# A change to a kernel

A Trainium2 kernel in raw Bass. Each change is traced through the code before it is run; then its result is given, and at the end why.

## The inputs

From the reference program:

~~~python
D_MODEL = 1024
BATCH = 1
SEQ = 512
DEPTH = 1
CONV_WIDTH = D_MODEL // 2
CONV_KERNEL = 31
N_HEADS = 8
HEAD_DIM = 64
ATT_WIDTH = N_HEADS * HEAD_DIM
N_BRANCH = 2
D_FF = -(-8 * D_MODEL // (3 * 256)) * 256
IN_COLS = 2 * CONV_WIDTH + 3 * ATT_WIDTH + N_BRANCH * D_MODEL
Q_BLOCK = 128
EPS = 1e-6
FOX_HEADS = 8
FOX_WIDTH = FOX_HEADS * HEAD_DIM
DIFF_HEADS = 4
DIFF_QK_DIM = 64
DIFF_V_DIM = 2 * DIFF_QK_DIM
DIFF_WIDTH = DIFF_HEADS * DIFF_V_DIM
MIX_WIDTH = FOX_WIDTH + DIFF_WIDTH
D_FF_2 = ((8 * D_MODEL + 767) // 768) * 256
BLOCK_Q = 128
NEG_INF = -1e30
SPLIT_SIZES = (
    FOX_WIDTH,
    FOX_WIDTH,
    FOX_WIDTH,
    FOX_HEADS,
    2 * DIFF_HEADS * DIFF_QK_DIM,
    2 * DIFF_HEADS * DIFF_QK_DIM,
    DIFF_WIDTH,
)
IN_WIDTH = sum(SPLIT_SIZES)
_drawn_inputs = setup_inputs
def setup_inputs(seed=0):
    out = dict(first_inputs(seed))
    for name, value in second_inputs(seed + 1).items():
        if name != "x":
            out[name + "_2"] = value
    return out
def setup_inputs(seed=0):
    import zlib
    import numpy as np
    out = dict(_drawn_inputs(seed))
    spreads = {}
    factors = {'pre_mix_g': 4.247,
     'post_mix_g': 4.002,
     'pre_ffn_g': 4.256,
     'post_ffn_g': 5.415,
     'conv_b': 4.513,
     'conv_ln_g': 7.31,
     'conv_ln_b': 7.859,
     'mix_norm_g_2': 4.346,
     'lambda_q1_2': 200.0,
     'lambda_k1_2': 4.554,
     'lambda_q2_2': 84.72,
     'lambda_k2_2': 23.272,
     'diff_norm_g_2': 24.225,
     'ffn_norm_g_2': 5.349,
     'final_norm_g_2': 23.182}
    for name, (base, spread) in spreads.items():
        noise = np.random.default_rng([zlib.crc32(name.encode()), seed]).standard_normal(out[name].shape)
        drawn = base * np.exp(spread * noise) if base else spread * noise
        out[name] = __import__('jax').numpy.asarray(drawn.astype(out[name].dtype))
    for name, factor in factors.items():
        out[name] = (out[name] * factor).astype(out[name].dtype)
    return out
~~~

## The kernel

This version passes the check below. Parts that the changes do not touch are left out, as marked.

~~~python
from contextlib import ExitStack
import concourse.bass as bass
from concourse import mybir
P = 128
D = 1024
SEQ = 512
KT = D // P
NB = SEQ // P
HEADS = 8
HD = 64
CT = 512 // P
TAPS = 31
PAD = TAPS - 1
FT = 2816 // P
DH = 4
EPS = 1e-6
# ... lines 17 to 19 left out
MEAN_MAX = 2.65845e36
# ... lines 21 to 24 left out
WIDE = P * NB * (NB + 1) // 2
# ... lines 26 to 30 left out
TOK = SEQ // 2
UNIT_AT, UNIT_W = (1, 3, 5, 0), (2, 2, 2, 1)
UNITS = [(0, 0), (0, 1), (0, 2)]
# ... lines 34 to 70 left out
def build(nc, t):
# ... lines 72 to 74 left out
    with ctx:
        top = [(nc.sbuf_base + 63) // 64 * 64]
        def place(name, shape, dt, at=None):
            size = 2 if dt == bf16 else 4
            for s in shape[1:]:
                size *= s
            if at is None:
                at = top[0]
                top[0] += (size + 63) // 64 * 64
            assert at + size <= 229376, name
            return nc.alloc_sbuf_tensor_at(name, shape, dt, offset=at)
        K = 1024
        x_at = top[0]
        x = place("x", [P, KT, SEQ], f32)
        gate_c = place("gate_c", [P, KT, SEQ], f32, at=x_at)
        h_at = top[0]
        h_hi = place("h_hi", [P, KT, SEQ], f32r)
        h_lo = place("h_lo", [P, KT, SEQ], f32r)
# ... lines 93 to 100 stand in the diff
        cols = place("cols", [P, NCOLS], f32)
        mod = place("mod", [P, 48], f32)
        gain = place("gain", [P, 4, KT], f32)
        ones_d = place("ones_d", [P, P], f32)
        ones_v = place("ones_v", [P, P], f32)
        ident = place("ident", [P, P], f32)
# ... lines 107 to 110 left out
        negones = place("negones", [P, P], f32r)
        qk_scale = place("qk_scale", [P, 2], f32)
        eps = place("eps", [P, 1], f32)
        mod_b = place("mod_b", [P, KT], f32)
# ... lines 115 to 120 stand in the diff
        acc = place("acc", [P, SEQ], f32)
        rstd = place("rstd", [P, SEQ], f32)
        sb_a = place("sb_a", [P, WIDE], f32, at=t_at)
        prob_f = [place(f"prob_f{i}", [P, WIDE], f32, at=t_at + 5 * K * i) for i in range(2)]
        c_all = place("c_all", [P, D], f32)
        A0 = top[0]
        ada0 = place("ada0", [P, FIRST_ADA, D], f32, at=A0)
# ... lines 128 to 131 left out
        v_hi = place("v_hi", [P, NB, SEQ], f32r, at=A0 + 32 * K)
        v_lo = place("v_lo", [P, NB, SEQ], f32r, at=A0 + 40 * K)
# ... lines 134 to 159 left out
        v2_hi = place("v2_hi", [P, NB, SEQ], f32r, at=A0 + 48 * K)
        v2_lo = place("v2_lo", [P, NB, SEQ], f32r, at=A0 + 56 * K)
        v3_hi = place("v3_hi", [P, NB, SEQ], f32r, at=A0 + 64 * K)
        v3_lo = place("v3_lo", [P, NB, SEQ], f32r, at=A0 + 72 * K)
# ... lines 164 to 168 left out
        slope = place("slope", [P, DH, P], f32r, at=A0 + 98 * K)
# ... lines 170 to 173 left out
        ps = ctx.enter_context(nc.psum_tensor("ps", [P, 8, SEQ], f32))
        def sem(name):
            return ctx.enter_context(nc.semaphore(name))
# ... lines 177 to 219 left out
        s_done, s_max, s_exp, p_ready, t_done = (sem("s_done"), sem("s_max"), sem("s_exp"), sem("p_ready"),
                                                 sem("t_done"))
        pt_hi_s, pt_ready, po_done, po_hi, po_ready = (sem("pt_hi_s"), sem("pt_ready"), sem("po_done"), sem("po_hi"),
                                                       sem("po_ready"))
        flog_b, flog_ln, fc_ready = sem("flog_b"), sem("flog_ln"), sem("fc_ready")
        lam_dot, lam_exp = sem("lam_dot"), sem("lam_exp")
# ... lines 226 to 231 stand in the diff
        QK = [0, 4, 1, 5, 2, 6, 3, 7]
        QK2_AT = [0, 1, 3, 4, 5, 6, 7, 8]
        K3_AT = [8, 9, 10, 11, 4, 5, 6, 7]
# ... lines 235 to 240 left out
        QK2_BANK = [3, 4, 5, 6, 7, 3, 4, 5, 6]
        V2_BANK = [7, 3, 4, 5]
        V3_BANK = [6, 7, 3, 4]
# ... lines 244 to 249 stand in the diff
        Q_AT = [0, 128, 384, 768]
        Q_BANK = [(0, 0), (0, 128), (1, 0), (2, 0)]
        def prob_of(n):
            return prob_f[n % 2] if n < HEADS else prob_d[n % 4]
        def weights_of(n):
            return n + 1 if n < HEADS else HEADS + (n - HEADS) // 2 + 1
        def v_last(name, tt):
            return (v_done[name], tt + 1) if tt < NB - 1 else (panel_used, FIRST[name] + 4)
# ... lines 258 to 265 left out
        def unit_count(s, j, part):
            return 4 * BY_SEVEN * s + UNIT_N[j, part] + 1
        def unit_part(p):
            s, n = UNIT[p]
            j, part = UNITS[n]
            return quad(j, UNIT_AT[part], UNIT_W[part]), SEQ * UNIT_W[part], 4 * BY_SEVEN * s + 4 * j + part + 1
# ... lines 272 to 278 left out
        def _(sp):
# ... lines 280 to 287 left out
            def pair_in(s, j):
                if j >= 2:
                    sp.wait_ge(unit_lo, unit_count(s, j - 2, 2))
                elif s == 1:
                    sp.wait_ge(po_done, HEADS + DH)
# ... lines 293 to 316 left out
        def _(pool):
            nc.gpsimd.memset(ones_d[:], 1.0 / D).then_inc(consts, 1)
            nc.gpsimd.memset(ones_v[:], 1.0 / P).then_inc(consts, 1)
            nc.gpsimd.memset(eps[:], EPS).then_inc(consts, 1)
            nc.gpsimd.memset(ident[:], 0.0).then_inc(consts, 1)
# ... lines 322 to 328 left out
            nc.gpsimd.affine_select(out=ident[:], in_=ident[:], compare_op=ALU.not_equal, fill=1.0, base=0,
# ... lines 330 to 337 left out
            nc.gpsimd.tensor_copy(ident_b[:], ident[:]).then_inc(consts, 1)
# ... lines 339 to 341 left out
            for k in range(KT):
                pool.wait_ge(ada_dots_done, 2 * k + 2)
                nc.gpsimd.tensor_scalar(gain[:, 0, k:k + 1], mod[:, KT + k:KT + k + 1], mod_b[:, k:k + 1],
                                        col("pre_mix_g", k), ALU.add, ALU.mult).then_inc(mod_ready, 1)
# ... lines 346 to 362 left out
        def _(act):
            seq, prepared = [0], [0]
            def link(ins):
                seq[0] += 1
                ins.then_inc(act_seq, 1)
                act.wait_ge(act_seq, seq[0])
            def tables(n):
                nc.scalar.add_instruction(mybir.InstLoadActFuncSet(name=f"I-{nc.next_id()}", act_func_set_id=n))
            def prepare(name, i):
                while prepared[0] <= min(FIRST[name] + i + AHEAD, N_PANELS - 1):
# ... lines 373 to 381 left out
                    nc.scalar.activation(w_hi[p % RING][:, 0:w], src, ACT.Copy).then_inc(hi_ready, 1)
# ... lines 383 to 389 left out
            def root(n):
# ... lines 391 to 394 left out
                nc.scalar.activation(rstd[:], ps[:, MS_BANK[n], :], ACT.Ln, bias=eps[:]).then_inc(ms_log, 1)
                act.wait_ge(ms_log, n)
                nc.scalar.activation(rstd[:], rstd[:], ACT.Exp, scale=-0.5).then_inc(rstd_ready, 1)
            def h_halves(n, shift_of=None, keep=False):
                for k in range(KT):
# ... lines 400 to 403 left out
                    else:
                        nc.scalar.activation(h_hi[:, k, :], t_buf[k % 2][:], ACT.Copy).then_inc(th_ready, 1)
# ... lines 406 to 408 left out
                    elif keep:
                        nc.scalar.activation(h_f[:, k, :], t_buf[k % 2][:], ACT.Copy).then_inc(hf_ready, 1)
# ... lines 411 to 414 left out
            def v_tiles(name, hi, banks):
                for tt in range(NB):
                    act.wait_ge(*v_last(name, tt))
                    nc.scalar.activation(hi[:, tt, :], ps[:, banks[tt], :], ACT.Copy).then_inc(hi_of[name], 1)
            def head_out(h, hi, ready, out):
                rows = slice(HD * (h % 2), HD * (h % 2) + HD)
                act.wait_ge(ready, h + 1)
                nc.scalar.activation(hi[rows, h // 2, :], ps[rows, 6, :], ACT.Copy).then_inc(out, 1)
# ... lines 423 to 444 left out
            def first_taps():
                act.wait_ge(u_ready, CT)
                for c in range(2, CT):
                    nc.scalar.activation(conv[:, c, :], u_pad[:, c, 0:SEQ], ACT.Identity,
                                         scale=col("conv_w", c * TAPS), bias=col("conv_b", c)).then_inc(tap_prod, 1)
            def products(n):
                for c, j in SUM_ORDER[tapped[0]:tapped[0] + n]:
                    if tapped[0] >= 3:
                        act.wait_ge(pool_tap, tapped[0] - 2)
                    nc.scalar.activation(tap_buf[tapped[0] % 3][:], u_pad[:, c, j:j + SEQ], ACT.Copy,
                                         scale=col("conv_w", c * TAPS + j)).then_inc(tap_prod, 1)
# ... lines 456 to 463 left out
            def soft(h):
# ... lines 465 to 472 left out
                nc.scalar.activation(sb_e[:], sb_e[:], ACT.Ln, bias=1.0).then_inc(z_exp, 1)
            def weight(h):
# ... lines 475 to 478 left out
                for c, lo, up in BY_KEY:
                    nc.scalar.activation(sb_a[:, lo:up], ps[:, zb + c, 0:up - lo], ACT.Exp).then_inc(a_exp, 1)
# ... lines 481 to 483 left out
                nc.scalar.activation(a_hi[:], sb_a[:], ACT.Copy).then_inc(a_hi_ready, 1)
            def gate_tile(i):
                used("gates", i)
                if i < KT:
                    nc.scalar.activation(gate_c[:, i, :], ps[:, GATE_BANK[i], :], ACT.Copy).then_inc(gate_out, 1)
# ... lines 489 to 513 left out
            for i in range(KT + 1, 2 * KT):
# ... lines 515 to 518 left out
                if i == 11:
                    for c in range(CT):
# ... lines 521 to 523 left out
                        nc.scalar.activation(sq[c % 2][:], conv[:, c, :], ACT.Square).then_inc(cv_sq, 1)
                if i == 12:
# ... lines 526 to 529 left out
                    nc.scalar.activation(rstd[:], rstd[:], ACT.Exp, scale=-0.5).then_inc(cv_rstd, 1)
                    for c in range(CT):
                        act.wait_ge(cv_aff, c + 1)
                        link(nc.scalar.activation(conv[:, c, :], conv[:, c, :], ACT.Silu, bias=col("conv_ln_b", c)))
                        nc.scalar.activation(cv_hi[:, c, :], conv[:, c, :], ACT.Copy).then_inc(cv_hi_s, 1)
# ... lines 535 to 539 left out
            for m in range(KT):
                prepare("merge", m + 1)
                act.wait_ge(mg_sum, m + 1)
                nc.scalar.activation(h_hi[:, m, :], t_buf[m % 2][:], ACT.Copy).then_inc(mg_hi, 1)
            act.wait_ge(mg_c, KT)
            nc.scalar.dma_start(x[:], t["x"]).then_inc(x_again, 16)
            def y_tiles(name, n, banks, y, last):
                for m in range(KT):
                    last(m)
                    act.wait_ge(sq_used, n * KT + m - 1)
                    nc.scalar.activation(sq[m % 2][:], ps[:, banks(m), :], ACT.Square).then_inc(sq_ready, 1)
                    nc.scalar.activation(y[:, m, :], ps[:, banks(m), :], ACT.Copy).then_inc(y_out[name], 1)
# ... lines 552 to 562 left out
            def ffn_in(s):
                name, seven = ("ffn_in1", "ffn_in2")[s], SEVENS[s]
                pairs0, units0 = BY_SEVEN * s, 4 * BY_SEVEN * s
                def split(i):
                    act.wait_ge(prod_of[name], i + 1)
                    nc.scalar.activation(act_hi[:, i, :], act_f[:, i, :], ACT.Copy).then_inc(act_hi_of[name], 1)
                def sum_hi(n):
                    act.wait_ge(s_made, 4 * s + n + 1)
                    nc.scalar.activation(s_hi[S_ORDER[n]][:], s_f[S_ORDER[n]][:], ACT.Copy).then_inc(s_hi_of, 1)
# ... lines 572 to 583 left out
                def copy_out(to, bank):
                    nc.scalar.activation(to, ps[:, bank, 0:TOK], ACT.Copy).then_inc(part_out, 1)
                def u3_out(j):
# ... lines 587 to 589 left out
                    copy_out(sq[1][:, 0:TOK], banks_of(j)[0])
# ... lines 591 to 596 left out
                nc.scalar.activation(s_hi["s3"], s_f["s3"][:], ACT.Copy).then_inc(s_hi_of, 1)
                for j in range(BY_SEVEN):
# ... lines 599 to 606 left out
                    copy_out(sq[0][:, 0:TOK], bank_a)
# ... lines 608 to 616 left out
                    copy_out(sq[1][:, TOK:SEQ], bank_b)
# ... lines 618 to 623 left out
                    copy_out(sq[0][:, TOK:SEQ], bank_a)
# ... lines 625 to 648 left out
            for k in range(KT):
                act.wait_ge(x_ready, KT + k + 1)
                square(4 * KT + k, sq[k % 2][:], x[:, k, :])
# ... lines 652 to 654 left out
            nc.scalar.activation(lam_s[:, 2:4], lam_s[:, 0:2], ACT.Exp).then_inc(lam_exp, 1)
            def flog_parts():
                act.wait_ge(flog_b, 1)
                link(nc.scalar.activation(t_buf[0][:], fc_f[:], ACT.Abs))
                link(nc.scalar.activation(t_buf[0][:], t_buf[0][:], ACT.Exp, scale=-1.0))
                nc.scalar.activation(t_buf[0][:], t_buf[0][:], ACT.Ln, bias=1.0).then_inc(flog_ln, 1)
# ... lines 661 to 667 left out
            def exps(n):
                for qb in range(NB):
                    bank, at = Q_BANK[qb]
                    w = P * (qb + 1)
                    act.wait_ge(s_max, NB * n + max(qb + 1, 2))
                    if qb == 0 and 2 <= n < HEADS:
                        act.wait_ge(t_done, weights_of(n - 2))
                    if qb == 0 and n == HEADS:
                        used("qk3", 7)
                    if qb == 0 and n >= HEADS + 4:
                        act.wait_ge(t_done, weights_of(n - 4))
                    nc.scalar.activation(prob_of(n)[:, Q_AT[qb]:Q_AT[qb] + w], ps[:, bank, at:at + w], ACT.Exp,
                                         bias=stat[:, n % 4, 0, qb:qb + 1],
                                         accum_out=stat[:, n % 4, 1, qb:qb + 1]).then_inc(s_exp, 1)
            def transposed(n):
# ... lines 683 to 685 left out
                for c, lo, up in BY_KEY:
                    nc.scalar.activation(pt_hi[:, lo:up], ps[:, 3 + c, 0:up - lo], ACT.Copy).then_inc(pt_hi_s, 1)
# ... lines 688 to 715 left out
            head_out(HEADS - 1, m_hi, po_done, po_hi)
            def square_head(h):
                act.wait_ge(dn_clamp, h + 1)
# ... lines 719 to 740 stand in the diff
                    prepare("wout_a", h + 2)
                    exps(HEADS + 2 * h + 5)
                if h:
                    hi_head(h - 1)
                square_head(h)
            root_head(DH - 1)
            hi_head(DH - 1)
            for m in range(KT):
# ... lines 749 to 751 left out
                square(5 * KT + m, sq[m % 2][:], x[:, m, :])
# ... lines 753 to 755 left out
            for m in range(KT):
# ... lines 757 to 759 left out
                square(6 * KT + m, sq[m % 2][:], x[:, m, :])
# ... lines 761 to 763 left out
        def _(dve):
            seq, taken, fed = [0], [0], [0]
            def link(ins):
                seq[0] += 1
                ins.then_inc(dve_seq, 1)
                dve.wait_ge(dve_seq, seq[0])
            def feed(name, i, dots=False):
                last = min(FIRST[name] + i + AHEAD, N_PANELS - 1)
                upto = ORDER_AT[last + 1] - 1 if dots else ORDER_AT[last]
                while taken[0] <= upto:
# ... lines 774 to 780 left out
                    elif what == "ada":
                        dve.wait_ge(raw_full[q % RAW], 16 * (q // RAW + 1))
                        nc.vector.scalar_tensor_tensor(out=raw[q % RAW][:], in0=raw[q % RAW][:], scalar=1.0,
                                                       in1=c_all[:], op0=ALU.mult, op1=ALU.mult,
# ... lines 785 to 802 left out
            def normalise(n, n_root, gain_of, shift_of=None, kept=None):
# ... lines 804 to 813 left out
                for k in range(KT):
# ... lines 815 to 818 left out
                    nc.vector.scalar_tensor_tensor(out=t_buf[k % 2][:], in0=x[:, k, :], scalar=gain_of(k),
                                                   in1=rstd[:], op0=ALU.mult, op1=ALU.mult).then_inc(t_ready, 1)
# ... lines 821 to 823 left out
            def add_normed(n, y, n_root, gain_of):
# ... lines 825 to 828 left out
                for k in range(KT):
                    if k >= 2:
                        dve.wait_ge(x_ready, KT * n + k - 1)
                    nc.vector.scalar_tensor_tensor(out=t_buf[k % 2][:], in0=y[:, k, :], scalar=gain_of(k),
                                                   in1=rstd[:], op0=ALU.mult, op1=ALU.mult).then_inc(yt_ready, 1)
# ... lines 834 to 836 left out
            def add_square(n):
# ... lines 838 to 840 left out
                nc.vector.tensor_tensor(acc[:], acc[:], sq[n % 2][:], ALU.add).then_inc(sq_used, 1)
            def taps(n):
                for c, j in TAP_ORDER[fed[0]:fed[0] + n]:
                    src = u_pad[:, c, j:j + SEQ]
                    if j == 0:
                        ins = nc.vector.tensor_scalar(conv[:, c, :], src, col("conv_w", c * TAPS), col("conv_b", c),
                                                      ALU.mult, ALU.add)
                    else:
                        dve.wait_ge(tap, TAP_N[c, j - 1] + 1)
                        ins = nc.vector.scalar_tensor_tensor(out=conv[:, c, :], in0=src,
                                                             scalar=col("conv_w", c * TAPS + j), in1=conv[:, c, :],
                                                             op0=ALU.mult, op1=ALU.add)
                    ins.then_inc(tap, 1)
                fed[0] = min(fed[0] + n, len(TAP_ORDER))
            def qk_lo_tile(name, i, bank, to, j, hi, lo, n):
                dve.wait_ge(hi_of[name], n)
                nc.vector.scalar_tensor_tensor(out=lo[:, to, :], in0=ps[:, bank, :], scalar=qk_scale[:, j:j + 1],
                                               in1=hi[:, to, :].bitcast(f32), op0=ALU.mult, op1=ALU.subtract)\
                    .then_inc(lo_of[name], 1)
            def v_tiles(name, hi, lo, banks):
                for tt in range(NB):
# ... lines 862 to 865 left out
            def ada_dot(i):
                dve.wait_ge(ada_in[i % KT], 32)
                nc.vector.scalar_tensor_tensor(out=ada0[:, i, :], in0=ada0[:, i, :], scalar=1.0, in1=c_all[:],
                                               op0=ALU.mult, op1=ALU.mult, accum_out=mod[:, i:i + 1])\
                    .then_inc(ada_dots_done, 1)
            def first_h(k):
# ... lines 872 to 874 left out
                nc.vector.scalar_tensor_tensor(out=t_buf[k % 2][:], in0=x[:, k, :], scalar=gain[:, 0, k:k + 1],
                                               in1=rstd[:], op0=ALU.mult, op1=ALU.mult).then_inc(t_ready, 1)
# ... lines 877 to 895 left out
            nc.vector.tensor_scalar(negones[:], ones_d[:], -float(D), None, ALU.mult).then_inc(tri_ready, 1)
            feed("glu", KT - 1)
            for c in range(CT):
                dve.wait_ge(glu_sig, c + 1)
                nc.vector.tensor_tensor(u_pad[:, c, PAD:PAD + SEQ], ps[:, 2 * c, :], t_buf[c % 2][:],
                                        ALU.mult).then_inc(u_ready, 1)
# ... lines 902 to 942 left out
            for i in range(KT + 1, 2 * KT):
# ... lines 944 to 952 left out
                if i == 13:
                    dve.wait_ge(cv_rstd, 1)
                    for c in range(CT):
                        nc.vector.scalar_tensor_tensor(out=conv[:, c, :], in0=conv[:, c, :],
                                                       scalar=col("conv_ln_g", c), in1=rstd[:], op0=ALU.mult,
                                                       op1=ALU.mult).then_inc(cv_aff, 1)
# ... lines 959 to 968 left out
            for m in range(KT):
# ... lines 970 to 974 left out
                nc.vector.tensor_tensor(sq[m % 2][:], ps[:, bank_a, :], gate_a[:, m, :], ALU.mult).then_inc(mg_a, 1)
# ... lines 976 to 979 left out
                nc.vector.tensor_tensor(t_buf[m % 2][:], t_buf[m % 2][:], sq[m % 2][:], ALU.add).then_inc(mg_sum, 1)
# ... lines 981 to 1000 left out
            def ffn_in(s):
# ... lines 1002 to 1027 left out
                for i in range(PLAIN):
# ... lines 1029 to 1038 left out
                    nc.vector.tensor_tensor(act_f[:, i, :], ps[:, 2 * i + 1, :], t_buf[i % 2][:], ALU.mult)\
# ... lines 1040 to 1045 left out
                def second_tokens(j):
                    dve.wait_ge(part_out, 4 * (pairs0 + j) + U3_OUT)
                    nc.vector.tensor_tensor(up[:, TOK:SEQ], sq[1][:, 0:TOK], sq[1][:, TOK:SEQ], ALU.add)\
                        .then_inc(part_sum, 1)
                def product(j):
                    dve.wait_ge(part_silu, 2 * (pairs0 + j) + SILU_C21)
                    dve.wait_ge(part_sum, 3 * (pairs0 + j) + C22)
                    nc.vector.tensor_tensor(act_f[:, PLAIN + j, :], up[:], t_buf[j % 2][:], ALU.mult)\
# ... lines 1054 to 1057 left out
                for j in range(BY_SEVEN):
# ... lines 1059 to 1079 left out
                    nc.vector.tensor_tensor(t_buf[j % 2][:, 0:TOK], ps[:, bank_c, 0:TOK], sq[0][:, 0:TOK], ALU.add)\
# ... lines 1081 to 1085 left out
                    nc.vector.tensor_tensor(up[:, 0:TOK], ps[:, bank_b, 0:TOK], sq[0][:, TOK:SEQ], ALU.add)\
# ... lines 1087 to 1097 left out
                link(nc.vector.memset(acc[:], 0.0))
# ... lines 1099 to 1107 left out
            link(nc.vector.tensor_tensor(mod[:, 40:48], mod[:, 40:48], col("ada_b", 40, KT), ALU.add))
            link(nc.vector.tensor_tensor(gain[:, 3, :], mod[:, 40:48], col("post_ffn_g", 0, KT), ALU.mult))
# ... lines 1110 to 1113 left out
            for i in range(2):
                nc.vector.scalar_tensor_tensor(out=lam4[:, 2 * i, :], in0=lam4[:, 2 * i, :], scalar=1.0,
                                               in1=lam4[:, 2 * i + 1, :], op0=ALU.mult, op1=ALU.mult,
                                               accum_out=lam_s[:, i:i + 1]).then_inc(lam_dot, 1)
            dve.wait_ge(lam_exp, 1)
            link(nc.vector.tensor_tensor(lam_s[:, 4:5], lam_s[:, 3:4], lam_s[:, 2:3], ALU.subtract))
            link(nc.vector.tensor_scalar(lam_s[:, 5:6], lam_s[:, 4:5], -LAM_INIT, None, ALU.add))
            link(nc.vector.tensor_scalar(lam_s[:, 6:7], col("diff_norm_g_2"), 1.0 - LAM_INIT, None, ALU.mult))
            def row_terms():
# ... lines 1123 to 1129 left out
                for h in range(DH):
                    nc.vector.tensor_scalar(slope[:, h, :], ones_d[:], D * 2.0 ** (-8.0 * (h + 1) / DH), None,
                                            ALU.mult).then_inc(sel_ready, 1)
            def flog_sums():
# ... lines 1134 to 1137 left out
                link(nc.vector.tensor_scalar(t_buf[1][:], fc_f[:], 0.0, None, ALU.min))
                dve.wait_ge(flog_ln, 1)
                link(nc.vector.tensor_tensor_scan(acc[:], t_buf[1][:], t_buf[0][:], 0.0, ALU.add, ALU.subtract))
                link(nc.vector.tensor_copy(fc_hl[0:32, :], acc[0:32, :]))
                link(nc.vector.tensor_tensor(sq[0][0:32, :], acc[0:32, :], fc_hl[0:32, :].bitcast(f32), ALU.subtract))
                nc.vector.tensor_copy(fc_hl[32:64, :], sq[0][0:32, :]).then_inc(fc_ready, 1)
                nc.vector.tensor_copy(fc_hl[64:96, :], acc[0:32, :]).then_inc(fc_ready, 1)
                nc.vector.tensor_copy(fc_hl[96:128, :], sq[0][0:32, :]).then_inc(fc_ready, 1)
# ... lines 1146 to 1154 left out
            def maxima(n):
                if n >= 4:
                    dve.wait_ge(p_ready, weights_of(n - 4))
                for qb in range(NB):
                    bank, at = Q_BANK[qb]
                    dve.wait_ge(s_done, NB * n + max(qb + 1, 2))
                    nc.vector.tensor_reduce(stat[:, n % 4, 0, qb:qb + 1], ps[:, bank, at:at + P * (qb + 1)],
                                            AX.X, ALU.max, negate=True).then_inc(s_max, 1)
            def fox_norm(n):
                dve.wait_ge(s_exp, NB * (n + 1))
                link(nc.vector.reciprocal(stat[:, n % 4, 2, :], stat[:, n % 4, 1, :]))
                for qb in range(NB):
                    part = prob_of(n)[:, Q_AT[qb]:Q_AT[qb] + P * (qb + 1)]
                    ins = nc.vector.tensor_scalar(part, part, stat[:, n % 4, 2, qb:qb + 1], None, ALU.mult)
                    if qb == NB - 1:
                        ins.then_inc(p_ready, 1)
            def low(n):
                for c, lo, up in BY_KEY:
                    dve.wait_ge(pt_hi_s, 3 * n + c + 1)
                    ins = nc.vector.tensor_tensor(pt_lo[:, lo:up], ps[:, 3 + c, 0:up - lo],
                                                  pt_hi[:, lo:up].bitcast(f32), ALU.subtract)
                    if c == 2:
# ... lines 1177 to 1200 stand in the diff
            maxima(0)
            feed("v2", 1)
            fox_norm(0)
            feed("v2", 2)
# ... lines 1205 to 1230 left out
            head_lo(HEADS - 1, m_hi, m_lo, po_hi, po_ready)
            def clamp_head(h):
                dve.wait_ge(dn_o, h + 1)
# ... lines 1234 to 1251 stand in the diff
                                               in1=m_hi[:, 8 + h, :].bitcast(f32), op0=ALU.mult,
                                               op1=ALU.subtract).then_inc(dn_ready, 1)
# ... lines 1254 to 1259 stand in the diff
            combine(0)
            feed("wout_a", 1)
# ... lines 1262 to 1277 stand in the diff
                    maxima(HEADS + 2 * h + 5)
                clamp_head(h)
# ... lines 1280 to 1285 stand in the diff
            dve.wait_ge(x_add["wout_a"], KT)
            def wout_step(m):
                if m == 0:
# ... lines 1289 to 1312 left out
            for k in range(KT):
                nc.vector.scalar_tensor_tensor(out=x[:, k, :], in0=x[:, k, :], scalar=col("final_norm_g_2", k),
                                               in1=rstd[:], op0=ALU.mult, op1=ALU.mult).then_inc(out_ready, 1)
        @block.tensor
        def _(pe):
# ... lines 1318 to 1342 left out
            def sum_over_features(n):
                pe.wait_ge(sq_used, KT * n)
                nc.tensor.matmul(ps[:, MS_BANK[n], :], ones_d[:], acc[:], start=True, stop=True).then_inc(ms_ready, 1)
            def sum_squares(n):
                for k in range(KT):
                    pe.wait_ge(sq_ready, KT * (n - 1) + k + 1)
                    nc.tensor.matmul(ps[:, MS_BANK[n], :], ones_d[:], sq[k % 2][:], start=k == 0, stop=k == KT - 1)\
# ... lines 1350 to 1356 left out
            def v_product(name, banks, free):
                for b in range(4):
                    halves_ready(name, b)
                    for tt in range(NB):
# ... lines 1361 to 1367 left out
                        if tt == NB - 1:
# ... lines 1369 to 1371 left out
            def busy(bank, n):
                for _ in range(n):
                    nc.tensor.matmul(ps[:, bank, 0:P], ones_d[:], ones_d[:], start=True, stop=True)
# ... lines 1375 to 1398 left out
            def scores(n):
# ... lines 1400 to 1402 left out
                for kb in range(NB):
# ... lines 1404 to 1406 left out
                for kb in range(NB):
# ... lines 1408 to 1414 left out
            def suffix_sums(n):
                pe.wait_ge(sp_ready, n + 1)
                for kb in range(NB):
                    c, at = KEY_BANK[kb]
                    bank = 3 * (n % 2) + c
                    for later in range(kb, NB):
# ... lines 1421 to 1427 left out
            def weighted_v(v_of, pair, ready):
                for kb in range(NB):
                    w = SEQ - P * kb
                    part = slice(KEY_AT[kb], KEY_AT[kb] + w)
# ... lines 1432 to 1434 left out
            def stick_out(n):
# ... lines 1436 to 1438 left out
                else:
                    pe.wait_ge(lo_of["v1"], NB)
# ... lines 1441 to 1515 left out
            def ffn_in(s, n):
# ... lines 1517 to 1522 left out
                first, second = slice(0, TOK), slice(TOK, SEQ)
# ... lines 1524 to 1527 left out
                def a22(k):
                    return h_hi[:, HALF + k, second], h_lo[:, HALF + k, second]
                def s3(k):
                    return h_hi[:, k, second], h_lo[:, k, second]
                def sums(which):
                    return lambda k: (s_hi[which][:, k, :], s_lo[which][:, k, :])
                def part(out, u, q, moving, opens=True):
# ... lines 1535 to 1542 left out
                def last_product(j):
                    u = unit(j, 3)
                    pe.wait_ge(part_out, 4 * (pairs0 + j) + U3_OUT)
                    part(ps[:, banks_of(j)[0], first], u, 0, a22, False).then_inc(panel_used, 1)
                pe.wait_ge(prod_of[name], 2)
                for j in range(BY_SEVEN):
# ... lines 1549 to 1553 left out
                    part(ps[:, bank_a, first], u, 1, a11).then_inc(part_done, 1)
                    if j == 0:
                        pe.wait_ge(s_lo_of, sums0 + 1)
                    part(ps[:, bank_b, first], u, 0, sums("s1")).then_inc(panel_used, 1)
# ... lines 1558 to 1563 left out
                    part(ps[:, bank_a, first], u, 1, sums("s2"), False).then_inc(part_done, 1)
                    if j:
                        pe.wait_ge(part_sum, 3 * (n - 1) + C11)
                    part(ps[:, bank_c, first], u, 0, a12).then_inc(panel_used, 1)
# ... lines 1568 to 1571 left out
                    part(ps[:, bank_b, first], u, 1, sums("s4"), False).then_inc(part_done, 1)
                    pe.wait_ge(part_out, 4 * n + U2_OUT)
                    part(ps[:, bank_a, first], u, 0, s3, False).then_inc(panel_used, 1)
                last_product(BY_SEVEN - 1)
            def ffn_out(name, ins_name):
                for m in range(KT):
                    for k in range(FT):
                        i, part = (FT * m + k) // 8, (FT * m + k) % 8
                        if part == 0 or k == 0:
# ... lines 1581 to 1585 left out
                        ins = mul(ps[:, OUT_BANK[m], :], panel(name, i, P * part),
                                  (act_hi[:, k, :], act_lo[:, k, :]), k == 0, k == FT - 1)
                        if part == 7:
# ... lines 1589 to 1609 left out
            def softmax_scores(n, q_tile, k_tile, row_term):
                rows = rows_of(n)
                for qb in range(NB):
                    bank, at = Q_BANK[qb]
                    if n and qb != 1:
                        pe.wait_ge(s_exp, NB * (n - 1) + max(qb + 1, 2))
                    nc.tensor.matmul(ps[:, bank, at + P * qb:at + P * (qb + 1)], ident_b[:], mask_qk[:],
                                     start=at == 0, stop=False, **free)
                for qb in range(NB):
                    bank, at = Q_BANK[qb]
                    w = P * (qb + 1)
                    queries = slice(P * qb, P * (qb + 1))
# ... lines 1622 to 1626 left out
            def transpose_map(n, buf):
                pe.wait_ge(p_ready, n + 1)
                if n:
                    pe.wait_ge(pt_ready, n)
                else:
                    pe.wait_ge(lo_of["v3"], NB)
                for qb in range(NB):
                    for kb in range(qb + 1):
                        c, at = KEY_BANK[kb]
                        at += P * (qb - kb)
                        ins = nc.tensor.transpose(ps[:, 3 + c, at:at + P],
                                                  buf[:, Q_AT[qb] + P * kb:Q_AT[qb] + P * (kb + 1)], ident[:])
# ... lines 1639 to 1645 left out
            def fox_out(i):
                pe.wait_ge(pt_ready, i + 1)
# ... lines 1648 to 1656 left out
            pe.wait_ge(sel_ready, 4 + DH)
# ... lines 1658 to 1662 left out
            for i in range(HEADS):
                transpose_map(i, prob_of(i))
# ... lines 1665 to 1669 left out
                elif i == HEADS - 2:
                    qk3(i + 1)
                    diff_scores(HEADS)
                else:
# ... lines 1674 to 1680 stand in the diff
                    pe.wait_ge(dn_eps, i)
                else:
                    pe.wait_ge(po_ready, HEADS)
                cols_ = slice(P * i, P * i + P)
# ... lines 1685 to 1696 left out
                ins.then_inc(panel_used if m % 2 else out_done_of["wout_a"], 1)
            fox_out(HEADS - 1)
            fox_part(0)
            diff_scores(HEADS + 2)
# ... lines 1701 to 1717 stand in the diff
                if k == CT - 1:
                    ins.then_inc(panel_used if m % 2 else out_done_of["wout_b"], 1)
            halves_ready("wout_b", 0)
            halves_ready("wout_b", 1)
# ... lines 1722 to 1737 left out
def kernel(**inputs):
# ... lines 1739 to 1754 left out
    flog = np.concatenate([w2[:, 1536:1544], np.zeros((D, P - HEADS), w2.dtype)], axis=1)
# ... lines 1756 to 1765 left out
    arrays = {
# ... lines 1767 to 1770 left out
        "ada": g["ada_w"][0].T.reshape(48, P, D),
        "glu": pairs(w1[:, 0:512], w1[:, 512:1024]).reshape(KT, P, KT, P).transpose(2, 1, 0, 3).reshape(KT, P, D),
# ... lines 1773 to 1798 left out
    return np.ascontiguousarray(y.transpose(1, 0, 2).reshape(D, SEQ).T)[None]
~~~

## The check

Each version is built for the chip and then run in the instruction-level simulator with its race detector on. The run must end, and the outputs must be finite and agree with the reference within bounds. A version can fail by a data race, a semaphore race, a deadlock, NaN or inf, wrong values, a read of memory that it has not written, or a refusal by the build. The simulator fills memory that was never written with NaN and refuses most reads of bytes that still belong to an earlier tile.

## Change 1, to the kernel above

~~~diff
--- before.py
+++ after.py
@@ -93,8 +93,7 @@
         y_ffn = place("y_ffn", [P, KT, SEQ], f32, at=h_at)
         prob_d = [place(f"prob_d{i}", [P, WIDE], f32, at=h_at + 5 * K * i) for i in range(4)]
         o_diff = place("o_diff", [P, DH, SEQ], f32, at=h_at + 20 * K)
-        down = place("down", [P, SEQ], f32, at=h_at + 28 * K)
-        root_down = place("root_down", [P, SEQ], f32, at=h_at + 30 * K)
+        diag = place("diag", [P, SEQ], f32, at=h_at + 28 * K)
         raw = [place(f"raw{i}", [P, PANEL], f32) for i in range(RAW)]
         w_hi = [place(f"w_hi{i}", [P, PANEL], f32r) for i in range(RING)]
         w_lo = [place(f"w_lo{i}", [P, PANEL], f32r) for i in range(RING)]
@@ -115,6 +114,7 @@
         lam4 = place("lam4", [P, 4, HD], f32)
         lam_s = place("lam_s", [P, 8], f32)
         stat = place("stat", [P, 4, 3, NB], f32)
+        down, root_down, limit, root_d = (place(n, [P, NB], f32) for n in ("down", "root_down", "limit", "root_d"))
         t_at = top[0]
         t_buf = [place(f"t_buf{i}", [P, SEQ], f32) for i in range(2)]
         sq = [place(f"sq{i}", [P, SEQ], f32) for i in range(2)]
@@ -226,6 +226,7 @@
         dn_sq, dn_ms, dn_eps, dn_rstd, dn_o, dn_norm, dn_hi, dn_ready = (
             sem("dn_sq"), sem("dn_ms"), sem("dn_eps"), sem("dn_rstd"), sem("dn_o"), sem("dn_norm"), sem("dn_hi"),
             sem("dn_ready"))
+        dn_diag, dn_row = sem("dn_diag"), sem("dn_row")
         dn_clamp, inverse, scaled, out_ready = sem("dn_clamp"), sem("inverse"), sem("scaled"), sem("out_ready")
         def col(name, i=0, n=1):
             return cols[:, COLS[name] + i:COLS[name] + i + n]
@@ -244,6 +245,7 @@
         WOUT_BANK = [0, 1, 2, 3, 4, 5, 7, 0]
         MS_BANK = {1: 7, 2: 5, 3: 6, 4: 0, 5: 1, 6: 6, 7: 0}
         CV_MEAN, CV_VAR = 3, 4
+        ROW_BANK = [3, 3, 3, 6]
         BY_KEY = [(0, 0, 512), (1, 512, 896), (2, 896, 1280)]
         KEY_AT = [0, 512, 896, 1152]
         KEY_BANK = [(0, 0), (1, 0), (2, 0), (2, 2 * P)]
@@ -719,22 +721,31 @@
                 nc.scalar.activation(sq[h % 2][:], t_buf[h % 2][:], ACT.Square).then_inc(dn_sq, 1)
             def root_head(h):
                 act.wait_ge(dn_eps, h + 1)
-                link(nc.scalar.activation(rstd[:], rstd[:], ACT.Ln))
-                nc.scalar.activation(rstd[:], rstd[:], ACT.Exp, scale=-0.5).then_inc(dn_rstd, 1)
+                link(nc.scalar.activation(root_d[:], root_d[:], ACT.Ln))
+                nc.scalar.activation(root_d[:], root_d[:], ACT.Exp, scale=-0.5).then_inc(dn_rstd, 1)
+            def scale_second(h):
+                n = HEADS + 2 * h + 1
+                act.wait_ge(inverse, 2 * h + 2)
+                for qb in range(NB):
+                    part = prob_of(n)[:, Q_AT[qb]:Q_AT[qb] + P * (qb + 1)]
+                    nc.scalar.activation(part, part, ACT.Copy, scale=stat[:, n % 4, 2, qb:qb + 1]).then_inc(scaled, 1)
             def hi_head(h):
                 act.wait_ge(dn_norm, h + 1)
                 nc.scalar.activation(m_hi[:, 8 + h, :], o_diff[:, h, :], ACT.Copy, scale=lam_s[:, 6:7])\
                     .then_inc(dn_hi, 1)
             prepare("wout_a", 0)
             exps(HEADS + 2)
+            scale_second(0)
             prepare("wout_a", 1)
             exps(HEADS + 3)
             for h in range(DH):
                 transposed(HEADS + h)
+                if h:
+                    root_head(h - 1)
+                if h + 1 < DH:
+                    scale_second(h + 1)
                 if h < 2:
                     exps(HEADS + 2 * h + 4)
-                if h:
-                    root_head(h - 1)
                 act.wait_ge(po_done, HEADS + h + 1)
                 nc.scalar.activation(o_diff[:, h, :], ps[:, 6, :], ACT.Copy).then_inc(dn_o, 1)
                 if h < 2:
@@ -1177,24 +1188,22 @@
                         ins.then_inc(pt_ready, 1)
             def qk3_lo(i):
                 qk_lo_tile("qk3", i, 7, K3_AT[i], i // 4, m_hi, m_lo, i + 1)
+            def inverses(h):
+                n = HEADS + 2 * h
+                sa, sb = stat[:, n % 4], stat[:, (n + 1) % 4]
+                dve.wait_ge(s_exp, NB * (n + 2))
+                link(nc.vector.reciprocal(sb[:, 2, :], sb[:, 1, :]))
+                nc.vector.reciprocal(sa[:, 2, :], sa[:, 1, :]).then_inc(inverse, 1)
+                nc.vector.tensor_scalar(sb[:, 2, :], sb[:, 2, :], lam_s[:, 5:6], None, ALU.mult).then_inc(inverse, 1)
             def combine(h):
                 n = HEADS + 2 * h
                 first, second = prob_of(n), prob_of(n + 1)
-                sa, sb = stat[:, n % 4], stat[:, (n + 1) % 4]
-                dve.wait_ge(s_exp, NB * (n + 2))
-                nc.vector.reciprocal(sa[:, 2, :], sa[:, 1, :]).then_inc(inverse, 1)
-                nc.vector.reciprocal(sb[:, 2, :], sb[:, 1, :]).then_inc(inverse, 1)
                 dve.wait_ge(inverse, 2 * h + 2)
-                link(nc.vector.tensor_scalar(sb[:, 2, :], sb[:, 2, :], lam_s[:, 5:6], None, ALU.mult))
-                for qb in range(NB):
-                    a, b = Q_AT[qb], Q_AT[qb] + P * (qb + 1)
-                    nc.vector.tensor_scalar(second[:, a:b], second[:, a:b], sb[:, 2, qb:qb + 1], None, ALU.mult)\
-                        .then_inc(scaled, 1)
                 for qb in range(NB):
                     a, b = Q_AT[qb], Q_AT[qb] + P * (qb + 1)
                     dve.wait_ge(scaled, NB * h + qb + 1)
                     ins = nc.vector.scalar_tensor_tensor(out=first[:, a:b], in0=first[:, a:b],
-                                                         scalar=sa[:, 2, qb:qb + 1], in1=second[:, a:b],
+                                                         scalar=stat[:, n % 4, 2, qb:qb + 1], in1=second[:, a:b],
                                                          op0=ALU.mult, op1=ALU.add)
                 ins.then_inc(p_ready, 1)
             feed("v2", 0)
@@ -1234,18 +1243,26 @@
                 nc.vector.tensor_scalar(t_buf[h % 2][:], o_diff[:, h, :], SQRT_MAX, -SQRT_MAX, ALU.min, ALU.max)\
                     .then_inc(dn_clamp, 1)
             def mean_head(h):
-                mean = ps[:, 6, :]
+                mean = ps[:, 6, 0:NB]
                 dve.wait_ge(dn_ms, h + 1)
                 nc.vector.tensor_scalar(down[:], mean, 2.0 ** 60, 2.0 ** -64, ALU.is_lt, ALU.max)
                 link(nc.vector.tensor_scalar(root_down[:], mean, 2.0 ** 60, 2.0 ** -32, ALU.is_lt, ALU.max))
-                link(nc.vector.scalar_tensor_tensor(out=acc[:], in0=mean, scalar=MEAN_MAX, in1=root_down[:],
+                link(nc.vector.scalar_tensor_tensor(out=limit[:], in0=mean, scalar=MEAN_MAX, in1=root_down[:],
                                                     op0=ALU.is_lt, op1=ALU.mult))
-                nc.vector.scalar_tensor_tensor(out=rstd[:], in0=mean, scalar=EPS, in1=down[:],
+                nc.vector.scalar_tensor_tensor(out=root_d[:], in0=mean, scalar=EPS, in1=down[:],
                                                op0=ALU.add, op1=ALU.mult).then_inc(dn_eps, 1)
+            def diagonals(h):
+                dve.wait_ge(dn_rstd, h + 1)
+                link(nc.vector.tensor_tensor(root_d[:], root_d[:], limit[:], ALU.mult))
+                if h:
+                    dve.wait_ge(dn_row, h)
+                for b in range(NB):
+                    nc.vector.tensor_scalar(diag[:, P * b:P * (b + 1)], ident[:], root_d[:, b:b + 1], None, ALU.mult)\
+                        .then_inc(dn_diag, 1)
             def normalise_head(h):
-                dve.wait_ge(dn_rstd, h + 1)
-                link(nc.vector.tensor_tensor(rstd[:], rstd[:], acc[:], ALU.mult))
-                nc.vector.tensor_tensor(o_diff[:, h, :], o_diff[:, h, :], rstd[:], ALU.mult).then_inc(dn_norm, 1)
+                dve.wait_ge(dn_row, h + 1)
+                nc.vector.scalar_tensor_tensor(out=o_diff[:, h, :], in0=o_diff[:, h, :], scalar=float(D),
+                                               in1=ps[:, ROW_BANK[h], :], op0=ALU.mult, op1=ALU.mult).then_inc(dn_norm, 1)
             def lo_head(h):
                 dve.wait_ge(dn_hi, h + 1)
                 nc.vector.scalar_tensor_tensor(out=m_lo[:, 8 + h, :], in0=o_diff[:, h, :], scalar=lam_s[:, 6:7],
@@ -1254,6 +1271,7 @@
             def fox_part(m):
                 dve.wait_ge(*half_last("wout_a", m))
                 nc.vector.tensor_tensor(x[:, m, :], x[:, m, :], ps[:, 7, :], ALU.add).then_inc(x_add["wout_a"], 1)
+            inverses(0)
             feed("wout_a", 0)
             fox_part(0)
             maxima(HEADS + 2)
@@ -1262,16 +1280,20 @@
             fox_part(1)
             maxima(HEADS + 3)
             for h in range(DH):
+                if h + 1 < DH:
+                    inverses(h + 1)
                 low(HEADS + h)
                 if h:
                     mean_head(h - 1)
                 fox_part((2, 4, 6, 7)[h])
+                if h:
+                    diagonals(h - 1)
                 if h < 2:
                     maxima(HEADS + 2 * h + 4)
+                if h + 1 < DH:
+                    combine(h + 1)
                 if h:
                     normalise_head(h - 1)
-                if h + 1 < DH:
-                    combine(h + 1)
                 if h < 2:
                     feed("wout_a", h + 2)
                     fox_part((3, 5)[h])
@@ -1280,6 +1302,7 @@
                 if h:
                     lo_head(h - 1)
             mean_head(DH - 1)
+            diagonals(DH - 1)
             normalise_head(DH - 1)
             lo_head(DH - 1)
             link(nc.vector.memset(acc[:], 0.0))
@@ -1674,7 +1697,14 @@
                     diff_scores(HEADS + 1)
             def mean_square(i):
                 pe.wait_ge(dn_sq, i + 1)
-                nc.tensor.matmul(ps[:, 6, :], ones_v[:], sq[i % 2][:], start=True, stop=True).then_inc(dn_ms, 1)
+                for b in range(NB):
+                    ins = nc.tensor.matmul(ps[:, 6, b:b + 1], sq[i % 2][:, P * b:P * (b + 1)], ones_v[:, 0:1],
+                                           start=True, stop=True)
+                ins.then_inc(dn_ms, 1)
+            def root_row(i):
+                pe.wait_ge(dn_diag, NB * (i + 1))
+                pe.wait_ge(pt_ready, HEADS + min(i + 2, DH))
+                nc.tensor.matmul(ps[:, ROW_BANK[i], :], ones_d[:], diag[:], start=True, stop=True).then_inc(dn_row, 1)
             def diff_out(i):
                 pe.wait_ge(pt_ready, HEADS + i + 1)
                 if i:
@@ -1701,17 +1731,22 @@
             fox_part(1)
             diff_scores(HEADS + 3)
             for i in range(DH):
+                if i >= 2:
+                    pe.wait_ge(dn_norm, i - 1)
                 transpose_map(HEADS + i, prob_of(HEADS + 2 * i))
                 if i:
                     mean_square(i - 1)
                 fox_part((2, 4, 6, 7)[i])
                 if i < 2:
                     diff_scores(HEADS + 2 * i + 4)
+                if i:
+                    root_row(i - 1)
                 diff_out(i)
                 if i < 2:
                     fox_part((3, 5)[i])
                     diff_scores(HEADS + 2 * i + 5)
             mean_square(DH - 1)
+            root_row(DH - 1)
             def wout_part(m, k):
                 ins = mul(ps[:, WOUT_BANK[m], :], panel("wout_b", m // 2, P * (CT * (m % 2) + k)),
                           (m_hi[:, 8 + k, :], m_lo[:, 8 + k, :]), k == 0, k == CT - 1)
~~~

### Trace

1. The hunks in the diff's order.
 - SBUF at h_at+28K: `down` and `root_down` ([P,512]) give way to `diag` [P,512].
 - Four [P,NB] tiles, `down, root_down, limit, root_d`, are placed before `t_at`.
 - Semaphores `dn_diag` and `dn_row` are added, and `ROW_BANK = [3,3,3,6]`.
 - ScalarE: `root_head` works on `root_d`. `scale_second` is new. `root_head` moves ahead of `exps`.
 - VectorE: `inverses` is split from `combine`. `mean_head` reads `ps[:, 6, 0:NB]`. `diagonals` is new. `normalise_head` reads PSUM. The loop is reordered.
 - TensorE: `mean_square` becomes four one-column matmuls. `root_row` is new. A `dn_norm` wait precedes `transpose_map`.

2. Space and aliasing. Four tiles of 16 bytes, rounded to 64, add 256 bytes. RING and RAW are left out, so no total can be formed. `diag` covers h_at+28K to 30K. `prob_d` ends at 20K and `o_diff` at 28K, so neither meets it. The old `down` used the same bytes earlier in the same phase, at `mean_head(0)`, and `diagonals(0)` writes later on the same queue. No overlap with `prob_d` or `o_diff` shows.

3. Arithmetic of the mean. `matmul(ps[:, 6, b:b+1], sq[:, P*b:P*(b+1)], ones_v[:, 0:1])` gives out[q] = sum over p of sq[p, 128b+q]/128, the mean over the 128 head features with tokens on partitions. Does each `start=True` destroy the earlier column? The Trainium skill's PSUM page says the flag clears bits over the bank, not data. Nothing accumulates across the four, so columns 0 to 3 keep their values. `dn_ms` rides the last matmul, and matmuls complete in order.

4. Arithmetic of the row. `diag[k, 128b+q] = ident[k,q]*root_d[k,b]`. `ones_d` holds 1/1024, so `root_row` gives root_d[q,b]/1024 on all partitions. `normalise_head` multiplies by `float(D)`, an exact power of two. Could `o_diff*1024` overflow before a zero factor? Only for magnitudes above about 3e35, which needs lambda near exp(83) in a narrow window below fp32 overflow. The printed inputs do not show that.

5. Operands. `normalise_head` has in0 in SBUF and in1 in PSUM, one PSUM tensor. `mean_head` has one PSUM input. Copy with a [P,1] scale pointer is legal on ScalarE. The fp32 matmul writes 512 columns, one bank.

6. First write of `ident` as read by VectorE: GpSimd writes it. Is VectorE ordered after it? `diagonals(0)` follows `low(HEADS)`, which waits `pt_hi_s`. ScalarE raised that after transposes that themselves read `ident`. The chain orders the read.

7. `inverses(0)` waits s_exp 40, meaning `exps(9)`. It now precedes `maxima(10)`. `exps(9)` comes before `exps(10)` on ScalarE and needs only `maxima(9)`, in the earlier section. Its exact place is left out. Both halves of `inverse` give 2. sb's reciprocal is linked before the scaling that rereads it.

8. `scale_second(0)` sits after `exps(10)`, which needs `maxima(10)`. That precedes `combine(0)`, so `scaled` 1..4 arrive. It waits inverse 2, already raised by `inverses(0)`. That value also proves exps(9) complete, which covers the in-place read of prob_d[1].

9. Loop trip 0. VectorE: `inverses(1)` waits s_exp 48 (exps(11), before the ScalarE loop), then low(8), fox_part(2), maxima(12), `combine(1)` waiting scaled 5..8. ScalarE: transposed(8), `scale_second(1)` on inverse 4, then exps(12). The wait of exps(12) on t_done 9 protects prob_d[0]. TensorE: diff_scores(12), then diff_out(0) after pt_ready 9. All proceed.

10. Trip 1. VectorE: `inverses(2)` waits s_exp 56, exps(13) of ScalarE trip 0, whose maxima(13) was issued in VectorE trip 0. Does it overwrite stat slot 1, read by `scale_second(0)`? `combine(0)` already waited scaled 4 on this queue. Then mean_head(0), diagonals(0) after dn_rstd 1, maxima(14), combine(2), normalise_head(0) after dn_row 1. ScalarE: transposed(9), root_head(0), scale_second(2). root_head(0) needs dn_eps 1, reached before VectorE stops at dn_rstd. TensorE: root_row(0) waits dn_diag 4 and pt_ready 10. No cycle.

11. Bank 3. `root_row(i-1)` in trip i waits pt_ready HEADS+i+1, so `low(HEADS+i)` has read banks 3 to 5, and it had waited for ScalarE's copies. The next transpose into bank 3: at i=2 TensorE waits dn_norm 1, at i=3 dn_norm 2. These match normalise_head(0) and (1), issued in VectorE trips 1 and 2, before the `low` that needs those transposes. Neither hazard nor cycle remains.

12. After trip 3, bank 3 holds root_row(2), and WOUT_BANK reaches 3 at m=3. Who orders normalise_head(2) before that? `root_row(3)` waits dn_diag 16. diagonals(3) follows normalise_head(2) on VectorE, whose queue the skill's TensorE page calls strict FIFO. The printed order puts root_row(3) before the wout_b products.

13. Bank 6. diff_out(i) waits dn_eps i, the last mean read. mean_square waits dn_sq, downstream of the copy to o_diff. root_row(3) waits dn_diag 16, after mean_head(3)'s reads. WOUT_BANK has no 6. MS_BANK[6] is 6, but its squares follow x additions that come after normalise_head(3) on VectorE.

14. Reuse of small tiles. `diag` is overwritten only after `dn_row` h, and root_row(h-1) raises that value. root_d goes VectorE, ScalarE (dn_eps), VectorE (dn_rstd), with a link before use as a scalar. mean_head(h) comes after diagonals(h-1), whose read of limit is linked, so limit is not lost. `down` is unlinked but two linked instructions follow before its read.

15. Trips 2 and 3. `inverses(3)` waits s_exp 64, exps(15) of ScalarE trip 1; scale_second(3) waits inverse 8; combine(3) waits scaled 13..16. At h=3 neither exists. Final: mean_square(3), mean_head(3), root_head(3), diagonals(3), root_row(3) with pt_ready min(5,4)=4 above HEADS, normalise_head(3) on dn_row 4. Counts agree.

16. Weighing. The riskiest new access is `root_row` writing bank 3 between transposes. It is closed by the pt_ready wait before it, by `pe.wait_ge(dn_norm, i - 1)` after it, and by dn_diag 16 at the end. What remains is the unseen space total and the distant overflow of step 4. The forecast is a pass.

Verdict before the run: it passes the check (chance of passing: 87 in 100).

### Result

The version passed the check.

## Why change 1 passed

A near version failed with a data race:

~~~text
PsumBankConflict: PSUM bank conflict (core 0): DVE READ(ps) and the earlier PE WRITE(ps) both use PSUM bank 3, partitions 0-31, and nothing orders them: the earlier instruction is PE instruction #5322 and engine DVE is only synchronized with PE instructions through #5310.
Prior Instruction I-12358 :  PE Matmult out=[dt.float32@ps_set+1536:[[4096, 128], [1, 512]]] in=[dt.float32r@m_hi_136_set+4096:[[6144, 128], [1, 512]], dt.float32r@w_lo0_66_set+512:[[1024, 128], [1, 128]]] start_tensor_calc=False stop_tensor_calc=False tile_size=(128, 128) tile_position=(0, 0) 
[cut]
~~~

From that version to this one:

~~~diff
--- before.py
+++ after.py
@@ -246,4 +246,5 @@
         MS_BANK = {1: 7, 2: 5, 3: 6, 4: 0, 5: 1, 6: 6, 7: 0}
         CV_MEAN, CV_VAR = 3, 4
+        ROW_BANK = [3, 3, 3, 6]
         BY_KEY = [(0, 0, 512), (1, 512, 896), (2, 896, 1280)]
         KEY_AT = [0, 512, 896, 1152]
@@ -1262,5 +1263,5 @@
                 dve.wait_ge(dn_row, h + 1)
                 nc.vector.scalar_tensor_tensor(out=o_diff[:, h, :], in0=o_diff[:, h, :], scalar=float(D),
-                                               in1=ps[:, 3, :], op0=ALU.mult, op1=ALU.mult).then_inc(dn_norm, 1)
+                                               in1=ps[:, ROW_BANK[h], :], op0=ALU.mult, op1=ALU.mult).then_inc(dn_norm, 1)
             def lo_head(h):
                 dve.wait_ge(dn_hi, h + 1)
@@ -1704,5 +1705,5 @@
                 pe.wait_ge(dn_diag, NB * (i + 1))
                 pe.wait_ge(pt_ready, HEADS + min(i + 2, DH))
-                nc.tensor.matmul(ps[:, 3, :], ones_d[:], diag[:], start=True, stop=True).then_inc(dn_row, 1)
+                nc.tensor.matmul(ps[:, ROW_BANK[i], :], ones_d[:], diag[:], start=True, stop=True).then_inc(dn_row, 1)
             def diff_out(i):
                 pe.wait_ge(pt_ready, HEADS + i + 1)
~~~

The easiest place to break is the last head. `root_row(DH - 1)` is followed by the `wout_b` products, and the one for m = 3 writes bank 3 through `WOUT_BANK`. The last `root_row` sits in bank 6 because of `ROW_BANK = [3, 3, 3, 6]`, and `WOUT_BANK` has no 6, so those products cannot touch the row that `normalise_head(3)` is reading.

In the near version both lines used `ps[:, 3, :]`. The blamed write starts at 1536, which is 3 × 512, so bank 3. Its inputs, `m_hi` at 4096 (tile 8) and `w_lo0` at 512, fit m = 3, k = 0. That product reads head 0 only; its own waits are not printed, but the message says that nothing orders it against the read. VectorE was synchronized through PE #5310, likely the last row matmul, while the write was #5322. The DVE read is likely `normalise_head(3)`.

The earlier rows in bank 3 are safe. `pe.wait_ge(dn_norm, i - 1)` guards the transposes at i = 2 and 3, and dn_diag 16 puts `normalise_head(2)` before the products.

The deciding rule, from the message and the Trainium skill's PSUM page, is that two engines' accesses to one bank and quadrant must be ordered. That page reports a collision as a hardware error with wrong data; neither version has a chip run here (not run).

The trace in hindsight. The forecast was right. Steps 12 and 13 decided it together. Step 12 puts `normalise_head(2)` before the bank 3 product through dn_diag 16, and step 13 notes "WOUT_BANK has no 6", which protects the last row only because it sits in bank 6; the near version kept that row in bank 3, which `WOUT_BANK` does hold. Step 16 named the bank 3 row among the transposes as riskiest, while the run points at the last row against the m = 3 product; the trace had closed both.

The pass settles the space total left open in step 2. For the tested inputs it also settles the overflow doubt of step 4; other inputs are not run. Step 7 leaves the exact place of `exps(9)` to left-out lines, and the waits inside the `wout_b` products are not printed either.

To carry over. When a change sends a per-head result through a PSUM bank, check the last head separately: list the next phase's writes to that bank and find what orders them after the reader, because the loop's own waits stop at its end.
